# A change to a kernel

A Trainium2 kernel in raw Bass. Each change is traced through the code before it is run; then its result is given, and at the end why.

## The inputs

From the reference program:

~~~python
D_MODEL = 1024
BATCH = 1
SEQ = 1024
DEPTH = 1
N_HEADS = 8
HEAD_DIM = 64
ATTN_WIDTH = N_HEADS * HEAD_DIM
IDX_HEADS = 8
IDX_DIM = 64
INDEX_TOPK_MAX = 256
CONV_WIDTH = 512
CONV_GROUPS = 8
CONV_K = 3
N_BRANCHES = 2
D_FF = 2816
FFN_CONV_K = 3
Q_BLOCK = 64
EPS = 1e-6
kernel_name = "hybrid_gated_dsa_shortconv_convffn"
SPLIT_SIZES = (
    ATTN_WIDTH,
    ATTN_WIDTH,
    ATTN_WIDTH,
    IDX_HEADS * IDX_DIM,
    IDX_DIM,
    IDX_HEADS,
    CONV_WIDTH,
    CONV_WIDTH,
    CONV_WIDTH,
    N_BRANCHES * D_MODEL,
)
IN_COLS = sum(SPLIT_SIZES)
_drawn_inputs = setup_inputs
def setup_inputs(seed: int = 0) -> dict:
    key = jax.random.key(seed)
    ks = jax.random.split(key, 16)
    f32 = jnp.float32
    def nrm(k, shape, scale):
        return jax.random.normal(k, shape, f32) * scale
    return {
        "x": jax.random.normal(ks[0], (BATCH, SEQ, D_MODEL), f32),
        "norm_mix_g": 1.0 + nrm(ks[1], (DEPTH, D_MODEL), 0.02),
        "w_in": nrm(ks[2], (DEPTH, D_MODEL, IN_COLS), D_MODEL ** -0.5),
        "b_gate": nrm(ks[3], (DEPTH, N_BRANCHES * D_MODEL), 0.02),
        "w_attn_out": nrm(ks[4], (DEPTH, ATTN_WIDTH, D_MODEL), ATTN_WIDTH ** -0.5),
        "conv_w": nrm(ks[5], (DEPTH, CONV_K, CONV_WIDTH), CONV_K ** -0.5),
        "w_conv_out": nrm(ks[6], (DEPTH, CONV_WIDTH, D_MODEL), CONV_WIDTH ** -0.5),
        "w_o": nrm(ks[7], (DEPTH, D_MODEL, D_MODEL), D_MODEL ** -0.5),
        "norm_ffn_g": 1.0 + nrm(ks[8], (DEPTH, D_MODEL), 0.02),
        "w_up": nrm(ks[9], (DEPTH, D_MODEL, 2 * D_FF), D_MODEL ** -0.5),
        "ffn_conv_w": nrm(ks[10], (DEPTH, FFN_CONV_K, 2 * D_FF), FFN_CONV_K ** -0.5),
        "w_down": nrm(ks[11], (DEPTH, D_FF, D_MODEL), D_FF ** -0.5),
        "norm_final_g": 1.0 + nrm(ks[12], (D_MODEL,), 0.02),
    }
def setup_inputs(seed=0):
    import zlib
    import numpy as np
    out = dict(_drawn_inputs(seed))
    spreads = {}
    factors = {'b_gate': 8.0, 'norm_ffn_g': 4.434, 'norm_final_g': 2.894}
    for name, (base, spread) in spreads.items():
        noise = np.random.default_rng([zlib.crc32(name.encode()), seed]).standard_normal(out[name].shape)
        drawn = base * np.exp(spread * noise) if base else spread * noise
        out[name] = __import__('jax').numpy.asarray(drawn.astype(out[name].dtype))
    for name, factor in factors.items():
        out[name] = (out[name] * factor).astype(out[name].dtype)
    return out
~~~

## The kernel

This version passes the check below. Parts that the changes do not touch are left out, as marked.

~~~python
from contextlib import ExitStack, contextmanager
import numpy as np
import concourse.bass as bass
from concourse import mybir
P = 128
D = 1024
S = 1024
DT = D // P
ST = S // P
NH = 8
HD = 64
PT_ = NH * HD // P
# ... lines 13 to 22 left out
PAIRS = ST * PT_
# ... lines 24 to 28 left out
C_K = 33
C_V = 37
C_GA = 41
# ... lines 32 to 42 left out
MASKED = -1e30
# ... lines 44 to 47 left out
def s_names(w):
    return [("s", w, 0), ("s", w, 1)] if wide(w) else [("s", w)]
def pt_names(w):
    return [("pt", w, 0), ("pt", w, 1)] if wide(w) else [("pt", w)]
DOTS = [(t, h) for t in range(2, ST) for h in range(NH)]
# ... lines 53 to 62 left out
def tickets():
# ... lines 64 to 72 left out
    order += [("ga", 0), ("vt", PT_ - 1)] + [("ga", e) for e in range(1, DT)]
    order += s_names(0) + s_names(1)
    for w in range(PAIRS + 1):
        t, p = divmod(w, PT_)
        a, b = (pt_names(w) if w < PAIRS else []), (s_names(w + 2) if w + 2 < PAIRS else [])
# ... lines 78 to 102 left out
def build(nc, xT, wts, consts, outT, bc_dram, ga_dram):
# ... lines 104 to 108 left out
    scale = float(HD) ** -0.5
    iw_scale = float(NH) ** -0.5 * float(HD) ** -0.5
    KB = 1024
    base = 16512
    X = base
    Q = X + 64 * KB
    M = Q + 80 * KB
    W = M + 18 * KB
    G = W + 28 * KB
    Z = G + 8 * KB
    def at(name, shape, dt, where):
        return nc.alloc_sbuf_tensor_at(name, [P, *shape], dt, offset=where)
    w_raw = at("w_raw", [3, 8, P], f32, W)
    w_hi = at("w_hi", [2, 8, P], f32r, W + 12 * KB)
    w_lo = at("w_lo", [2, 8, P], f32r, W + 20 * KB)
    stage = at("stage", [2, S], f32, G)
# ... lines 125 to 128 left out
    iw_tok = at("iw_tok", [ST, NH], f32, Z + 2304)
    negmax = at("negmax", [4], f32, Z + 2560)
    sums = at("sums", [2, NH], f32, Z + 2592)
    top8 = at("top8", [8], f32, Z + 2656)
    recips = at("recips", [2, NH], f32, Z + 2688)
    nrm_acc = at("nrm_acc", [S], f32, Z + 3 * KB)
    xn_hi = at("xn_hi", [DT, S], f32r, X)
    xn_lo = at("xn_lo", [DT, S], f32r, X + 32 * KB)
    x_in = at("x_in", [DT, S], f32, Q)
    nrm_wide = [at("nrm_wide0", [ST, P], f32, M + 2 * KB), at("nrm_wide1", [ST, P], f32, Q + 60 * KB)]
    rrms = [at("rrms0", [S], f32, M + 6 * KB), at("rrms1", [S], f32, Q + 56 * KB)]
    iq_raw = at("iq_raw", [2, S], f32, M + 10 * KB)
    iq_both = at("iq_both", [NH, S], f32r, Q + 48 * KB)
    iq_lo = at("iq_lo", [2, S], f32r, Q + 32 * KB)
    ik_hi = at("ik_hi", [S], f32r, Q + 40 * KB)
    ik_lo = at("ik_lo", [S], f32r, Q + 44 * KB)
    rel = at("rel", [2, S], f32, G)
    conv_h = at("conv_h", [CT, S], f32, Q)
    conv_c = at("conv_c", [CT, S], f32, Q + 16 * KB)
    conv_b = at("conv_b", [CT, S], f32, Q + 32 * KB)
# ... lines 149 to 164 stand in the diff
    at_lo = at("at_lo", [PT_, S], f32r, X + 48 * KB)
    gate_in = at("gate_in", [2, 2, S], f32, M)
    mg_hi = at("mg_hi", [DT, S], f32r, Q)
    mg_lo = at("mg_lo", [DT, S], f32r, Q + 32 * KB)
    h = at("h", [DT, S], f32, X)
    xm_hi = at("xm_hi", [DT, S], f32r, X + 32 * KB)
    xm_lo_parts = [at("xm_lo0", [4, S], f32r, Q + 64 * KB), at("xm_lo1", [4, S], f32r, M)]
    up_out = at("up_out", [2, S], f32, Q)
    ff_t = at("ff_t", [4, S], f32, Q + 8 * KB)
    u_hi = at("u_hi", [2, 2, S], f32r, Q + 24 * KB)
    u_lo = at("u_lo", [2, 2, S], f32r, Q + 40 * KB)
    result = at("result", [DT, S], f32, Q)
    ctx = ExitStack()
    with ctx:
        pair = [ctx.enter_context(nc.psum_tensor(f"pair{i}", [P, S], f32)) for i in range(4)]
        def sem(name):
            return ctx.enter_context(nc.semaphore(name))
        const_in = sem("const_in")
        x_loaded = [sem(f"x_loaded{d}") for d in range(DT)]
        w_loaded = [sem(f"w_loaded{s}") for s in range(3)]
        w_hi_done, w_lo_done = sem("w_hi_done"), sem("w_lo_done")
        out_ready = sem("out_ready")
        evacuated = [sem(f"evacuated{i}") for i in range(4)]
        fixed_ready, ident_zero = sem("fixed_ready"), sem("ident_zero")
        square_done, acc_done, newton = sem("square_done"), sem("acc_done"), sem("newton")
        var_done, sqrt_done, wide_done = sem("var_done"), sem("sqrt_done"), sem("wide_done")
        gained_hi, gained_lo, gained_used = sem("gained_hi"), sem("gained_lo"), sem("gained_used")
        x_scaled, xn_hi_done = sem("x_scaled"), sem("xn_hi_done")
        xn_lo_done = {"dve": sem("xn_lo_done_dve"), "pool": sem("xn_lo_done_pool")}
        iq_moved = [[sem(f"iq{p}_{what}_moved") for what in ("odd_hi", "odd_lo", "even_lo")] for p in range(PT_)]
        idx_scaled, idx_lo_done = sem("idx_scaled"), sem("idx_lo_done")
        ik_hi_done = sem("ik_hi_done")
        ik_copied = [sem("ik_hi_copied"), sem("ik_lo_copied")]
        iq_hi_done = sem("iq_hi_done")
        score_step, causal_done = sem("score_step"), sem("causal_done")
        topk_step, mask_done = sem("topk_step"), sem("mask_done")
        conv_step, conv_hi_done, conv_lo_done = sem("conv_step"), sem("conv_hi_done"), sem("conv_lo_done")
        gc_done, co_copied, bc_done = sem("gc_done"), sem("co_copied"), sem("bc_done")
# ... lines 203 to 208 stand in the diff
        rc_widened, at_scaled = sem("rc_widened"), sem("at_scaled")
        pt_hi_done, at_hi_done, at_lo_done = sem("pt_hi_done"), sem("at_hi_done"), sem("at_lo_done")
        gate_loaded = [sem("gate_loaded0"), sem("gate_loaded1")]
        merged, mg_hi_done, mg_lo_done = sem("merged"), sem("mg_hi_done"), sem("mg_lo_done")
        first_up_copied, first_up_scaled = sem("first_up_copied"), sem("first_up_scaled")
        tap2_done, tap1_done, tap0_done = sem("tap2_done"), sem("tap1_done"), sem("tap0_done")
        silu_done, ff_done, u_hi_done, u_lo_done = sem("silu_done"), sem("ff_done"), sem("u_hi_done"), sem("u_lo_done")
        result_gained = sem("result_gained")
        result_scaled = {"dve": sem("result_scaled_dve"), "pool": sem("result_scaled_pool")}
        out_stored = [sem("out_stored0"), sem("out_stored1")]
        block = ctx.enter_context(nc.Block())
        def wait_output(eng, name, more=0):
            eng.wait_ge(out_ready, U[name] + 1 + more)
# ... lines 222 to 227 left out
        def psum(name):
            return pair[PLACE[name][0]]
        def freed(name):
            return evacuated[PLACE[name][0]]
        def logits_of(w, a):
            n = (w // PT_ + 1) * P
            return (("s", w, a), slice(0, n)) if wide(w) else (("s", w), slice(a * HALF, a * HALF + n))
        def transposed(name):
            w = name[1]
            nk = w // PT_ + 1
            if wide(w):
                return w, psum(name)[:, 0:nk * P].rearrange("p (k q) -> p k q", q=P), \
                    lambda buf: buf[:, w % 2, 0:nk, name[2]]
            both = psum(name)[:].rearrange("p (a k q) -> p a k q", a=2, q=P)
# ... lines 242 to 247 left out
        last_of += [("ga", e) for e in range(8)] + [("ao", 2 * j + 1) for j in range(4)] + [("wo", e) for e in range(8)]
# ... lines 249 to 254 left out
        def _(sp):
            def load_chunk(c, lap=None):
                if c >= 3:
                    sp.wait_ge(w_lo_done, c - 2 + (0 if lap is None else 12 * lap))
                src = wts[c] if lap is None else wts[ds(c + 12 * lap, 1)].rearrange("a p n -> p (a n)")
                sp.dma_start(w_raw[:, c % 3].rearrange("p a b -> p (a b)"), src).then_inc(w_loaded[c % 3], 16)
            sp.dma_start(const[:], consts).then_inc(const_in, 16)
            for d in range(DT):
                if d < 2:
                    load_chunk(d)
                sp.dma_start(x_in[:, d], xT[d]).then_inc(x_loaded[d], 16)
            def move_queries(p):
                even, odd, low = iq_both[:, 2 * p].bitcast(f32), iq_both[:, 2 * p + 1].bitcast(f32), iq_lo[:, p % 2].bitcast(f32)
                sp.wait_ge(iq_hi_done, p + 1)
                sp.dma_start(odd[0:HD], even[HD:P]).then_inc(iq_moved[p][0], 16)
                sp.wait_ge(idx_lo_done, p + 2)
# ... lines 271 to 278 stand in the diff
                j, at_end = divmod(c - (C_GROUP + 2 + 5), 3)
                if at_end == 0 and 0 <= j < 4:
                    for e in (2 * j, 2 * j + 1):
                        sp.wait_ge(bc_done, e + 1)
                        sp.dma_start(bc_dram[e], conv_c[:, 2 + e % 2]).then_inc(bc_stored[e % 2], 16)
                e = c - (C_GA + 5)
# ... lines 285 to 290 stand in the diff
                sp.wait_ge(ga_stored[n], 16 * DT // 2)
            for e in range(DT):
                if e >= 2:
                    sp.wait_ge(merged, e - 1)
                sp.dma_start(gate_in[:, e % 2, 0], ga_dram[e]).then_inc(gate_loaded[e % 2], 16)
                sp.dma_start(gate_in[:, e % 2, 1], bc_dram[e]).then_inc(gate_loaded[e % 2], 16)
                if e == 1:
                    sp.wait_ge(at_scaled, ST - 1 + PT_)
                    for d in range(DT):
                        sp.dma_start(h[:, d], xT[d]).then_inc(x_loaded[d], 16)
            for c in range(C_AO + 5, C_FF + 6):
                load_chunk(c)
            with sp.Fori(0, 5) as i:
                for n in range(12):
                    load_chunk(C_FF + 6 + n, i)
            for d in range(DT):
                who = "dve" if d in result_of["dve"] else "pool"
                sp.wait_ge(result_scaled[who], result_of[who].index(d) + 1)
                sp.dma_start(outT[d], result[:, d]).then_inc(out_stored[d % 2], 16)
            for n in range(2):
                sp.wait_ge(out_stored[n], 16 * DT // 2)
        @block.tensor
        def _(pe):
# ... lines 314 to 316 left out
            def three(out, w_h, w_l, x_h, x_l, first, last):
                nc.tensor.matmul(out, w_h, x_h, start=first, stop=False)
                nc.tensor.matmul(out, w_h, x_l, start=False, stop=False)
                return nc.tensor.matmul(out, w_l, x_h, start=False, stop=last)
            def product(name, slot, blocks, x_h, x_l, each_k=None, between=None, used=None):
                both = [slice(0, HALF), slice(HALF, S)]
                def step(n, b, cols):
                    return three(psum(name)[:, cols], w_hi[:, slot, b], w_lo[:, slot, b],
                                 x_h(n)[:, cols], x_l(n)[:, cols], n == 0, n == len(blocks) - 1)
                if between is None:
                    for cols in both:
                        for n, b in enumerate(blocks):
                            if each_k is not None and cols == both[0]:
                                each_k(n)
                            last = step(n, b, cols)
                else:
                    for n, b in enumerate(blocks):
                        between(n)
                        if each_k is not None:
                            each_k(n)
                        for cols in both:
                            last = step(n, b, cols)
                        if used is not None and n < len(blocks) - 1:
                            last.then_inc(used, 1)
                last.then_inc(out_ready, 1)
            def chunk(c, names, x_h, x_l, each_k=None, lap=None, laps_psum=0, between=None, used=None):
                pe.wait_ge(w_lo_done, c + 1 + (0 if lap is None else 12 * lap))
                per = 8 // len(names)
                for n, name in enumerate(names):
                    take_pair(name, laps=laps_psum)
                    product(name, c % 2, range(n * per, (n + 1) * per), x_h, x_l, each_k, between, used)
            def norm_sum(n):
# ... lines 349 to 353 left out
                for t in range(ST):
                    last = nc.tensor.matmul(psum(name)[:, t:t + 1], nrm_acc[:, t * P:(t + 1) * P], ones[:, 0:1],
                                            start=True, stop=True)
                last.then_inc(out_ready, 1)
            def norm_spread(n):
# ... lines 359 to 361 left out
                for t in range(ST):
                    last = nc.tensor.transpose(psum(name)[:, t * P:(t + 1) * P], nrm_wide[min(n, 1)][:, t], ident[:])
                last.then_inc(out_ready, 1)
            def from_xn():
                return (lambda k: xn_hi[:, k]), (lambda k: xn_lo[:, k])
            def first_two(n, k):
# ... lines 368 to 370 left out
                for half in range(2):
                    cols = slice(half * HALF, (half + 1) * HALF)
                    last = three(psum(name)[:, cols], w_hi[:, n, k], w_lo[:, n, k],
                                 xn_hi[:, k, cols], xn_lo[:, k, cols], k == 0, k == DT - 1)
                if k == DT - 1:
                    last.then_inc(out_ready, 1)
# ... lines 377 to 386 left out
            chunk(C_IQ + 1, [("iq", 1)], *from_xn(), between=lambda n: norm_spread(0) if n == 5 else None)
            chunk(C_IQ + 2, [("iq", 2)], *from_xn())
            take_pair("iw_tok")
            pe.wait_ge(idx_scaled, 1)
            for t in range(ST):
                last = nc.tensor.transpose(psum("iw_tok")[:, t * NH:(t + 1) * NH],
                                           stage[HD:HD + NH, 0, t * P:(t + 1) * P], ident[HD:HD + NH, HD:HD + NH])
            last.then_inc(out_ready, 1)
            chunk(C_IQ + 3, [("iq", 3)], *from_xn(), between=lambda k: None, used=gained_used)
            for s in ik_copied:
                pe.wait_ge(s, 16)
            def dots(t, hh):
# ... lines 399 to 403 left out
                for k0 in range(0, (t + 1) * P, HALF):
                    cols = slice(k0, min(k0 + HALF, (t + 1) * P))
                    q = iq_both[:, hh, t * P:(t + 1) * P]
                    nc.tensor.matmul(psum(name)[:, cols], q, ik_hi[:, cols], start=True, stop=False)
                    last = nc.tensor.matmul(psum(name)[:, cols], q, ik_lo[:, cols], start=False, stop=True)
                last.then_inc(out_ready, 1)
            for n in range(3 * CT):
                def between(k):
                    for d in dots_before(n, k):
                        dots(*d)
                chunk(C_CONV + n, [("conv", n)], *from_xn(),
                      each_k=xn_ready if n == 0 else None, between=between if n < MIXED else None)
            for j in range(4):
                chunk(C_GROUP + 3 * j, [("gc", 2 * j)], *from_xn())
                chunk(C_GROUP + 3 * j + 1, [("gc", 2 * j + 1)], *from_xn())
                chunk(C_GROUP + 3 * j + 2, [("co", 2 * j), ("co", 2 * j + 1)],
                      lambda k: cv_hi[:, k], lambda k: cv_lo[:, k],
                      each_k=(lambda k: pe.wait_ge(conv_lo_done, k + 1)) if j == 0 else None)
            for p in range(PT_):
                chunk(C_Q + p, [("q", p)], *from_xn())
            for p in range(PT_):
                chunk(C_K + p, [("k", p)], *from_xn())
            def v_transposes(p):
                take_pair(("vt", p))
                wait_evacuated(pe, ("v", p))
                for t in range(ST):
                    last = nc.tensor.transpose(psum(("vt", p))[:, t * P:(t + 1) * P],
                                               stage[:, 0, t * P:(t + 1) * P], ident[:])
                last.then_inc(out_ready, 1)
            for p in range(PT_):
                chunk(C_V + p, [("v", p)], *from_xn())
                if p:
# ... lines 436 to 456 stand in the diff
                name = pt_names(w)[a if wide(w) else 0]
                c0 = 0 if wide(w) else a * HALF
                if wide(w) or a == 0:
                    take_pair(name)
                pe.wait_ge(exp_done, 2 * w + a + 1)
                for kb in range(w // PT_ + 1):
                    last = nc.tensor.transpose(psum(name)[:, c0 + kb * P:c0 + (kb + 1) * P],
                                               probs[:, w % 2, a, kb * P:(kb + 1) * P], ident[:])
                if wide(w) or a == 1:
                    last.then_inc(out_ready, 1)
            def probs_times_v(w):
                t, p = divmod(w, PT_)
                take_pair(("o", w))
                for name in pt_names(w):
                    wait_evacuated(pe, name)
                for kb in range(t + 1):
                    last = three(psum(("o", w))[:, 0:2 * P], v_hi[:, kb, p * P:(p + 1) * P],
                                 v_lo[:, kb, p * P:(p + 1) * P],
                                 pt_hi[:, w % 2, kb].rearrange("p a q -> p (a q)"),
                                 pt_lo[:, w % 2, kb].rearrange("p a q -> p (a q)"), kb == 0, kb == t)
                last.then_inc(out_ready, 1)
            def reciprocals(t):
                name = ("sums", t)
                take_pair(name)
                pe.wait_ge(rc_widened, t + 1)
# ... lines 482 to 488 stand in the diff
                    logits(w, a)
            for w in range(PAIRS + 1):
                if w < PAIRS and wide(w):
                    for a in range(2):
                        transpose_probs(w, a)
                        if w + 2 < PAIRS:
                            logits(w + 2, a)
                elif w < PAIRS:
                    for a in range(2):
                        transpose_probs(w, a)
                    for a in range(2):
# ... lines 500 to 504 left out
                if w == PAIRS - 1:
                    reciprocals(ST - 1)
            for j in range(4):
                chunk(C_AO + j, [("ao", 2 * j), ("ao", 2 * j + 1)], lambda k: at_hi[:, k], lambda k: at_lo[:, k],
                      each_k=(lambda k: pe.wait_ge(at_lo_done, k + 1)) if j == 0 else None)
            for e in range(DT):
                chunk(C_WO + e, [("wo", e)], lambda k: mg_hi[:, k], lambda k: mg_lo[:, k],
                      each_k=(lambda k: pe.wait_ge(mg_lo_done, k + 1)) if e == 0 else None)
            def up(g, m, c, more=None, laps=0):
                chunk(c + m, [("up", g, m)], lambda k: xm_hi[:, k], xm_lo,
                      each_k=(lambda k: pe.wait_ge(gained_lo, DT + k + 1)) if g == 0 and m == 0 else None,
                      lap=more, laps_psum=laps)
            def down(g, c, more=None, laps=0):
                pe.wait_ge(u_lo_done, 2 * g + 2 + (0 if more is None else 4 * more))
                for n in range(2):
                    chunk(c + n, [("dn", g, 4 * n + e) for e in range(4)],
# ... lines 521 to 536 left out
        def _(act):
            A = nc.scalar
            def split(c, lap=None):
# ... lines 540 to 542 left out
                A.copy(w_hi[:, c % 2], w_raw[:, c % 3]).then_inc(w_hi_done, 1)
            def square(n, d, src):
                if DT * n + d >= 2:
                    act.wait_ge(acc_done, DT * n + d - 1)
                A.activation(stage[:, d % 2], src[:, d], ACT.Square).then_inc(square_done, 1)
            def gained(d, src, g0, hi):
                A.activation(hi[:, d], src[:, d], ACT.Copy, scale=const[:, g0 + d:g0 + d + 1]).then_inc(gained_hi, 1)
            def sqrt(n):
                act.wait_ge(var_done, n + 1)
                A.activation(small[:, 8:16], small[:, 0:8], ACT.Sqrt).then_inc(sqrt_done, 1)
            def spread(n):
                wait_output(act, f"n{n}_bc")
                A.copy(rrms[min(n, 1)][:], psum(f"n{n}_bc")[:]).then_inc(freed(f"n{n}_bc"), 1)
# ... lines 556 to 567 left out
            A.copy(stage[0:HD + NH, 0], psum("ikw")[0:HD + NH]).then_inc(freed("ikw"), 1)
            wait_output(act, ("iq", 0))
            A.copy(stage[:, 1], psum(("iq", 0))[:]).then_inc(freed(("iq", 0)), 1)
# ... lines 571 to 575 left out
            A.copy(ik_hi[0:HD], stage[0:HD, 0]).then_inc(ik_hi_done, 1)
            act.wait_ge(idx_scaled, 2)
            A.copy(iq_both[:, 0], stage[:, 1]).then_inc(iq_hi_done, 1)
            act.wait_ge(ik_hi_done, 1)
            act.dma_start(ik_hi[HD:P].bitcast(f32), ik_hi[0:HD].bitcast(f32)).then_inc(ik_copied[0], 16)
            act.wait_ge(idx_lo_done, 1)
            act.dma_start(ik_lo[HD:P].bitcast(f32), ik_lo[0:HD].bitcast(f32)).then_inc(ik_copied[1], 16)
            for p in range(1, PT_):
                if p == PT_ - 1:
                    for d in range(DT):
# ... lines 586 to 590 left out
                        A.copy(xn_hi[:, d], x_in[:, d]).then_inc(xn_hi_done, 1)
# ... lines 592 to 594 left out
                A.copy(iq_both[:, 2 * p], iq_raw[:, p % 2]).then_inc(iq_hi_done, 1)
            def relu(t, hh):
                name, n, number = ("dots", t, hh), (t + 1) * P, NH * (t - 2) + hh
# ... lines 598 to 600 left out
                A.activation(rel[:, hh % 2, 0:n], psum(name)[:, 0:n], ACT.Relu).then_inc(freed(name), 1)
            after(C_IQ + PT_ - 1)
            def conv_hi(p):
                act.wait_ge(conv_step, 5 * (p + 1))
                A.copy(cv_hi[:, p], conv_b[:, p]).then_inc(conv_hi_done, 1)
            for n in range(3 * CT):
                p, which = divmod(n, 3)
# ... lines 608 to 610 left out
                A.copy((conv_h, conv_c, conv_b)[which][:, p], psum(("conv", n))[:]).then_inc(freed(("conv", n)), 1)
# ... lines 612 to 614 left out
            for j in range(4):
                for n in range(2):
# ... lines 617 to 622 left out
                    A.activation(conv_c[:, n], psum(("gc", e))[:], ACT.Sigmoid,
                                 bias=const[:, T_BIAS + DT + e:T_BIAS + DT + e + 1]).then_inc(freed(("gc", e)), 1)
# ... lines 625 to 628 left out
                for n in range(2):
                    e = 2 * j + n
                    wait_output(act, ("co", e))
                    if e >= 2:
                        act.wait_ge(bc_stored[e % 2], 16 * (e // 2))
                    A.copy(conv_c[:, 2 + n], psum(("co", e))[:]).then_inc(freed(("co", e)), 1)
                after(C_GROUP + 3 * j + 2)
            for p in range(PT_):
                wait_output(act, ("q", p))
                if p == 0:
                    for n in range(2):
                        act.wait_ge(bc_stored[n], 16 * DT // 2)
                A.copy(q_raw[:, p], psum(("q", p))[:]).then_inc(freed(("q", p)), 1)
                after(C_Q + p)
# ... lines 643 to 673 stand in the diff
                if e >= 2:
                    act.wait_ge(ga_stored[e % 2], 16 * (e // 2))
# ... lines 676 to 687 stand in the diff
                if wide(w) or a == 1:
                    wait_evacuated(act, logits_of(w, a)[0])
                else:
                    act.wait_ge(first_max_done, w + 1)
                if t >= 2 and p == 0 and a == 0:
                    act.wait_ge(recip_done, t - 1)
                k, c = 2 * (w % 2) + a, 2 * p + a
                A.activation(x, x, ACT.Exp, scale=-1.0, bias=negmax[:, k:k + 1],
                             accum_out=sums[:, t % 2, c:c + 1]).then_inc(exp_done, 1)
            def probs_hi(name):
                w, src, place = transposed(name)
                wait_output(act, name)
                if w >= 2:
                    wait_output(act, ("o", w - 2))
                A.copy(place(pt_hi), src).then_inc(pt_hi_done, 1)
            def outputs(w):
                t, p = divmod(w, PT_)
                name = ("o", w)
                wait_output(act, name)
                cols = slice(t * P, (t + 1) * P)
                A.copy(q_raw[0:HD, p, cols], psum(name)[0:HD, 0:P])
                A.copy(q_raw[HD:P, p, cols], psum(name)[HD:P, P:2 * P]).then_inc(freed(name), 1)
            def reciprocals(t):
                wait_output(act, ("sums", t))
                if t >= 2:
                    act.wait_ge(at_scaled, t - 1)
                A.copy(rc_tok[:, t % 2].rearrange("p a b -> p (a b)"),
                       psum(("sums", t))[:, 0:PT_ * P]).then_inc(freed(("sums", t)), 1)
# ... lines 716 to 722 stand in the diff
                if w >= 2:
                    outputs(w - 2)
                if w == PAIRS:
                    reciprocals(ST - 1)
                    attention_hi(0)
                    attention_hi(1)
                if PT_ <= w < PAIRS and w % PT_ == 1:
                    reciprocals(w // PT_ - 1)
                names = pt_names(w) if w < PAIRS else []
                for n in range(2):
                    if n < len(names):
                        probs_hi(names[n])
                    if w + 1 < PAIRS:
                        exponentials(w + 1, n)
                if w % PT_ == 0 and w // PT_ + 1 < ST:
                    q_split(w // PT_ + 1)
            attention_hi(2)
            attention_hi(3)
            for e in range(DT):
                act.wait_ge(merged, e + 1)
                A.copy(mg_hi[:, e], stage[:, e % 2]).then_inc(mg_hi_done, 1)
# ... lines 744 to 756 left out
            def tap2(g, m, col, laps=0):
# ... lines 758 to 761 left out
                A.activation(ff_t[:, m], up_out[:, m % 2], ACT.Copy, scale=const[:, col]).then_inc(tap2_done, 1)
            def ffn_group(g, c, first=False, i=None):
# ... lines 764 to 766 left out
                for m in range(4):
# ... lines 768 to 772 left out
                    col = slice(col, col + 1) if i is None else ds(col + 24 * i, 1)
                    wait_output(act, ("up", g, m), 24 * j)
                    if first and m == 0:
                        A.copy(up_out[:, 0], psum(("up", 0, 0))[:]).then_inc(freed(("up", 0, 0)), 1)
# ... lines 777 to 784 left out
                    if m in (1, 3):
# ... lines 786 to 788 left out
                        A.activation(stage[:, m // 2], ff_t[:, m - 1], ACT.Silu).then_inc(silu_done, 1)
                    if m == 2:
                        ffn_hi(g, 0, groups, j)
            def ffn_hi(g, a, groups, j):
                act.wait_ge(ff_done, 2 * groups + a + 1)
                A.copy(u_hi[:, (g + 1) % 2, a], ff_t[:, 2 * a + 1]).then_inc(u_hi_done, 1)
# ... lines 795 to 805 left out
            for d in range(DT):
                wait_evacuated(act, ("dn", FT // 2 - 1, d))
                square(2, d, h)
                A.activation(result[:, d], h[:, d], ACT.Copy,
# ... lines 810 to 813 left out
        def _(pool):
            G_ = nc.gpsimd
            def lo(c, lap=None):
                pool.wait_ge(w_hi_done, c + 1 + (0 if lap is None else 12 * lap))
                G_.tensor_tensor(w_lo[:, c % 2], w_raw[:, c % 3], w_hi[:, c % 2].bitcast(f32),
                                 ALU.subtract).then_inc(w_lo_done, 1)
            G_.memset(ident[:], 0.0).then_inc(ident_zero, 1)
            G_.memset(ones[:], 1.0).then_inc(fixed_ready, 1)
            G_.memset(mask[:, 0:mask_at(2)], 0.0).then_inc(ident_zero, 1)
            pool.wait_ge(ident_zero, 2)
            G_.affine_select(out=ident[:], in_=ident[:], compare_op=ALU.not_equal, fill=1.0, base=0,
                             pattern=[[-1, P]], channel_multiplier=1).then_inc(fixed_ready, 1)
            for t in range(2):
                diag = mask[:, mask_at(t) + t * P:mask_at(t + 1)]
                last = G_.affine_select(out=diag, in_=diag, compare_op=ALU.is_ge, fill=MASKED, base=0,
                                        pattern=[[-1, P]], channel_multiplier=1)
            last.then_inc(fixed_ready, 1)
            for c in range(C_CONV + 1):
                lo(c)
            for d in xn_lo_of["pool"]:
                pool.wait_ge(xn_hi_done, d + 1)
                G_.tensor_tensor(xn_lo[:, d], x_in[:, d], xn_hi[:, d].bitcast(f32),
                                 ALU.subtract).then_inc(xn_lo_done["pool"], 1)
            def causal(t):
                pool.wait_ge(score_step, NH * (t - 1))
                diag = mask[:, mask_at(t) + t * P:mask_at(t + 1)]
                G_.affine_select(out=diag, in_=diag, compare_op=ALU.is_ge, fill=ACAUSAL, base=0,
                                 pattern=[[-1, P]], channel_multiplier=1).then_inc(causal_done, 1)
            for c in range(C_CONV + 1, C_GROUP + 4):
                lo(c)
                if C_CONV + 2 <= c < C_CONV + ST:
                    causal(c - C_CONV)
                if c in (C_CONV + 10, C_CONV + 13, C_GROUP + 2):
                    for p in {C_CONV + 10: (0,), C_CONV + 13: (1,), C_GROUP + 2: (2, 3)}[c]:
                        pool.wait_ge(conv_hi_done, p + 1)
                        G_.tensor_tensor(cv_lo[:, p], conv_b[:, p], cv_hi[:, p].bitcast(f32),
                                         ALU.subtract).then_inc(conv_lo_done, 1)
            for j in range(4):
                lo(C_GROUP + 3 * j + 4)
                for n in range(2):
                    e = 2 * j + n
                    wait_evacuated(pool, ("gc", e))
                    wait_evacuated(pool, ("co", e))
                    G_.tensor_tensor(conv_c[:, 2 + n], conv_c[:, 2 + n], conv_c[:, n],
                                     ALU.mult).then_inc(bc_done, 1)
                if j < 3:
                    lo(C_GROUP + 3 * j + 5)
                    lo(C_GROUP + 3 * j + 6)
            for c in range(C_GROUP + 14, C_K + 2):
                lo(c)
            for p in range(PT_):
# ... lines 865 to 871 stand in the diff
                wait_evacuated(pool, ("vt", p))
                G_.tensor_tensor(v_lo[:, :, p * P:(p + 1) * P],
                                 stage[:, 1].rearrange("p (t c) -> p t c", c=P),
                                 v_hi[:, :, p * P:(p + 1) * P].bitcast(f32), ALU.subtract).then_inc(v_lo_done, 1)
            for p in range(PT_):
                lo(C_V + p + 2)
                if p:
                    v_lo_part(p - 1)
            lo(C_GA + 2)
            v_lo_part(PT_ - 1)
            for c in range(C_GA + 3, C_AO + 2):
                lo(c)
            def widen(t):
# ... lines 885 to 887 left out
                G_.tensor_copy(rc_wide[:, t % 2].rearrange("p a (b c) -> p (a b) c", c=HD),
                               recips[:, t % 2].unsqueeze(2).to_broadcast([P, NH, HD])).then_inc(rc_widened, 1)
            def scale_outputs(t, pairs=slice(0, PT_)):
# ... lines 891 to 893 left out
                x = q_raw[:, pairs, t * P:(t + 1) * P]
                G_.tensor_tensor(x, x, rc_tok[:, t % 2, pairs], ALU.mult).then_inc(at_scaled, 1)
            for t in range(ST):
# ... lines 897 to 899 left out
            for p in range(PT_):
                scale_outputs(ST - 1, slice(p, p + 1))
            for c in range(C_AO + 2, C_FF + 6):
                lo(c)
            def u_lo_part(g, a, n):
                pool.wait_ge(u_hi_done, n)
                G_.tensor_tensor(u_lo[:, (g + 1) % 2, a], ff_t[:, 2 * a + 1], u_hi[:, (g + 1) % 2, a].bitcast(f32),
                                 ALU.subtract).then_inc(u_lo_done, 1)
# ... lines 908 to 918 left out
            for n, d in enumerate(result_of["pool"]):
                pool.wait_ge(result_gained, d + 1)
                wait_evacuated(pool, "n2_bc")
                G_.tensor_tensor(result[:, d], result[:, d], rrms[1][:], ALU.mult).then_inc(result_scaled["pool"], 1)
        @block.vector
        def _(dve):
# ... lines 925 to 930 left out
            def accumulate(n, d):
# ... lines 932 to 934 left out
                if d == 0:
                    if n:
                        wait_output(dve, f"n{n - 1}_sum")
                    V.tensor_copy(nrm_acc[:], stage[:, 0]).then_inc(acc_done, 1)
                else:
                    V.tensor_tensor(nrm_acc[:], nrm_acc[:], stage[:, d % 2], ALU.add).then_inc(acc_done, 1)
            def norm_rms(n):
# ... lines 942 to 946 left out
                V.tensor_scalar(v, psum(a)[:, 0:ST], 1.0 / D, EPS, ALU.mult, ALU.add).then_inc(freed(a), 1)
# ... lines 948 to 959 left out
                V.tensor_copy(nrm_wide[min(n, 1)][:], y.unsqueeze(2).to_broadcast([P, ST, P])).then_inc(wide_done, 1)
            def gained_low(n, d, src, g0, lo_part, hi):
                dve.wait_ge(gained_hi, DT * n + d + 1)
                V.scalar_tensor_tensor(lo_part, src[:, d], const[:, g0 + d:g0 + d + 1], hi[:, d].bitcast(f32),
                                       ALU.mult, ALU.subtract).then_inc(gained_lo, 1)
# ... lines 965 to 971 left out
            x = stage[0:HD + NH, 0]
            V.tensor_tensor(x, x, rrms[0][0:HD + NH], ALU.mult).then_inc(idx_scaled, 1)
            wait_evacuated(dve, ("iq", 0))
            V.tensor_tensor(stage[:, 1], stage[:, 1], rrms[0][:], ALU.mult).then_inc(idx_scaled, 1)
            def scale_iq(p):
# ... lines 977 to 979 left out
                V.tensor_tensor(iq_raw[:, p % 2], psum(("iq", p))[:], rrms[0][:], ALU.mult).then_inc(freed(("iq", p)), 1)
            def iq_low(p):
# ... lines 982 to 990 left out
                V.tensor_tensor(iq_lo[:, p % 2], iq_raw[:, p % 2] if p else stage[:, 1], hi,
                                ALU.subtract).then_inc(idx_lo_done, 1)
# ... lines 993 to 997 left out
            V.tensor_tensor(ik_lo[0:HD], stage[0:HD, 0], ik_hi[0:HD].bitcast(f32),
                            ALU.subtract).then_inc(idx_lo_done, 1)
# ... lines 1000 to 1006 left out
            def xn_low(d):
                dve.wait_ge(xn_hi_done, d + 1)
                V.tensor_tensor(xn_lo[:, d], x_in[:, d], xn_hi[:, d].bitcast(f32),
                                ALU.subtract).then_inc(xn_lo_done["dve"], 1)
# ... lines 1011 to 1016 left out
            V.tensor_scalar(iw_tok[:].rearrange("p t h -> p (t h)"), psum("iw_tok")[:, 0:ST * NH], iw_scale, None,
                            ALU.mult).then_inc(freed("iw_tok"), 1)
# ... lines 1019 to 1062 left out
            convolve(0)
            convolve(1)
            topk_rounds(3, 11)
            convolve(2)
            convolve(3)
            topk_rounds(3, ROUNDS - 11)
            choose(3)
            topk_rounds(4, ROUNDS)
            choose(4)
            for t in range(5, ST):
                topk_rounds(t, ROUNDS)
                choose(t)
# ... lines 1075 to 1080 stand in the diff
                t = w // PT_
                n = (t + 1) * P
                name, cols = logits_of(w, a)
                wait_output(dve, name)
                if w >= 2:
                    wait_output(dve, pt_names(w - 2)[a if wide(w - 2) else 0])
                k = 2 * (w % 2) + a
                ins = V.tensor_tensor_reduce(out=probs[:, w % 2, a, 0:n], in0=psum(name)[:, cols],
                                             in1=mask[:, mask_at(t):mask_at(t + 1)], scale=-scale, scalar=3e38,
                                             op0=ALU.add, op1=ALU.min, accum_out=negmax[:, k:k + 1])
                if wide(w) or a == 1:
                    ins.then_inc(freed(name), 1)
                else:
                    ins.then_inc(first_max_done, 1)
            def probs_lo(name):
                w, src, place = transposed(name)
                dve.wait_ge(pt_hi_done, pt_number[name])
                V.tensor_tensor(place(pt_lo), src, place(pt_hi).bitcast(f32), ALU.subtract).then_inc(freed(name), 1)
            q_split(0)
# ... lines 1100 to 1102 left out
            for w in range(PAIRS):
                t, p = divmod(w, PT_)
                if p == PT_ - 1:
                    dve.wait_ge(exp_done, NH * (t + 1))
# ... lines 1107 to 1114 left out
                if p == 0 and t + 1 < ST:
                    q_split(t + 1)
            for p in range(PT_):
                dve.wait_ge(at_hi_done, p + 1)
                V.tensor_tensor(at_lo[:, p], q_raw[:, p], at_hi[:, p].bitcast(f32), ALU.subtract).then_inc(at_lo_done, 1)
            def merge_lo(e):
                dve.wait_ge(mg_hi_done, e + 1)
                V.tensor_tensor(mg_lo[:, e], stage[:, e % 2], mg_hi[:, e].bitcast(f32),
                                ALU.subtract).then_inc(mg_lo_done, 1)
            for e in range(DT):
# ... lines 1125 to 1128 left out
                V.tensor_tensor(stage[:, e % 2], psum(("ao", e))[:], gate_in[:, e % 2, 0],
                                ALU.mult).then_inc(freed(("ao", e)), 1)
                wait_evacuated(dve, ("ao", e))
                V.tensor_tensor(stage[:, e % 2], stage[:, e % 2], gate_in[:, e % 2, 1], ALU.add).then_inc(merged, 1)
# ... lines 1133 to 1135 left out
            def add_to_h(name, e, more=0):
                wait_output(dve, name, more)
                V.tensor_tensor(h[:, e], psum(name)[:], h[:, e], ALU.add).then_inc(freed(name), 1)
# ... lines 1139 to 1150 left out
            def conv_taps(g, m, groups, i=None):
# ... lines 1152 to 1156 left out
                if i is not None or g or m:
# ... lines 1158 to 1160 left out
                    V.tensor_tensor(src, psum(("up", g, m))[:], rrms[1][:], ALU.mult).then_inc(freed(("up", g, m)), 1)
# ... lines 1162 to 1167 left out
            def gate_times_value(g, a, groups, i=None):
                dve.wait_ge(silu_done, 2 * groups + a + 1)
                dve.wait_ge(tap0_done, 4 * groups + 2 * a + 2)
                V.tensor_tensor(ff_t[:, 2 * a + 1], ff_t[:, 2 * a + 1], stage[:, a], ALU.mult).then_inc(ff_done, 1)
# ... lines 1172 to 1196 left out
def pack(w_in, w_attn_out, w_conv_out, w_o, w_up, w_down):
# ... lines 1198 to 1200 left out
    ikw[:, 0:HD] = w_in[:, IK0:IK0 + HD]
    ikw[:, HD:HD + NH] = w_in[:, IW0:IW0 + NH]
# ... lines 1203 to 1250 left out
~~~

## The check

Each version is built for the chip and then run in the instruction-level simulator with its race detector on. The run must end, and the outputs must be finite and agree with the reference within bounds. A version can fail by a data race, a semaphore race, a deadlock, NaN or inf, wrong values, a read of memory that it has not written, or a refusal by the build. The simulator fills memory that was never written with NaN and refuses most reads of bytes that still belong to an earlier tile.

## Change 1, to the kernel above

~~~diff
--- before.py
+++ after.py
@@ -149,16 +149,17 @@
     cv_hi = at("cv_hi", [CT, S], f32r, Q + 48 * KB)
     cv_lo = at("cv_lo", [CT, S], f32r, Q + 64 * KB)
     q_raw = at("q_raw", [PT_, S], f32, Q)
-    k_hi = at("k_hi", [PT_, S], f32r, Q + 16 * KB)
-    k_lo = at("k_lo", [PT_, S], f32r, Q + 32 * KB)
+    k_both = at("k_both", [NH, S], f32r, Q + 16 * KB)
+    k_lo = at("k_lo", [2, S], f32r, G)
     v_hi = at("v_hi", [ST, NH * HD], f32r, Q + 48 * KB)
     v_lo = at("v_lo", [ST, NH * HD], f32r, Q + 64 * KB)
     mask = at("mask", [ST * (ST + 1) // 2 * P], f32, M)
-    probs = at("probs", [2, 2, S], f32, X)
-    qs_hi = at("qs_hi", [2, PT_, P], f32r, X + 16 * KB)
-    qs_lo = at("qs_lo", [2, PT_, P], f32r, X + 20 * KB)
-    rc_wide = at("rc_wide", [2, PT_, P], f32, X + 24 * KB)
-    rc_tok = at("rc_tok", [2, PT_, P], f32, X + 28 * KB)
+    qs_twice = at("qs_twice", [2, PT_, 2, P], f32r, X)
+    qs_hi = at("qs_hi", [2, PT_, P], f32r, X + 8 * KB)
+    qs_lo = at("qs_lo", [2, PT_, P], f32r, X + 12 * KB)
+    probs = at("probs", [2, 2, S], f32, X + 16 * KB)
+    rc_wide = at("rc_wide", [2, PT_, P], f32, G)
+    rc_tok = at("rc_tok", [2, PT_, P], f32, G + 4 * KB)
     pt_hi = at("pt_hi", [2, ST, 2, P], f32r, X + 32 * KB)
     pt_lo = at("pt_lo", [2, ST, 2, P], f32r, X + 48 * KB)
     at_hi = at("at_hi", [PT_, S], f32r, X + 32 * KB)
@@ -203,6 +204,9 @@
         bc_stored = [sem("bc_stored0"), sem("bc_stored1")]
         ga_stored = [sem("ga_stored0"), sem("ga_stored1")]
         k_staged, k_lo_done, v_staged, v_lo_done = sem("k_staged"), sem("k_lo_done"), sem("v_staged"), sem("v_lo_done")
+        k_moved = [[sem(f"k{p}_{what}_moved") for what in ("odd_hi", "even_lo", "odd_lo")] for p in range(PT_)]
+        q_moved = [[sem(f"q_moved{parity}_{n}") for n in range(4)] for parity in range(2)]
+        xn_used = sem("xn_used")
         qs_hi_done, qs_lo_done = sem("qs_hi_done"), sem("qs_lo_done")
         first_max_done = sem("first_max_done")
         exp_done, recip_done = sem("exp_done"), sem("recip_done")
@@ -271,8 +275,26 @@
                 sp.dma_start(odd[HD:P], low[HD:P]).then_inc(iq_moved[p][1], 16)
                 sp.wait_ge(iq_moved[p][0], 16)
                 sp.dma_start(even[HD:P], low[0:HD]).then_inc(iq_moved[p][2], 16)
+            def move_keys(p):
+                sp.wait_ge(k_lo_done, p + 1)
+                k_even, k_odd = k_both[:, 2 * p].bitcast(f32), k_both[:, 2 * p + 1].bitcast(f32)
+                low = k_lo[:, p % 2].bitcast(f32)
+                sp.dma_start(k_odd[HD:P], k_even[HD:P]).then_inc(k_moved[p][0], 16)
+                sp.dma_start(k_odd[0:HD], low[HD:P]).then_inc(k_moved[p][2], 16)
+                sp.wait_ge(k_moved[p][0], 16)
+                sp.dma_start(k_even[HD:P], low[0:HD]).then_inc(k_moved[p][1], 16)
+            def move_tile_queries(t):
+                sp.wait_ge(qs_hi_done, t + 1)
+                if t >= 2:
+                    wait_output(sp, s_names(PT_ * (t - 1) - 1)[-1])
+                for n in range(4):
+                    a, half = divmod(n, 2)
+                    sp.dma_start(qs_twice[half * HD:half * HD + HD, t % 2, :, a].bitcast(f32),
+                                 qs_hi[a * HD:a * HD + HD, t % 2].bitcast(f32)).then_inc(q_moved[t % 2][n], 16)
             for c in range(2, C_AO + 5):
                 load_chunk(c)
+                if 0 <= c - (C_K + 5) < PT_:
+                    move_keys(c - (C_K + 5))
                 if c in (6, 7, 8):
                     for p in {6: (0, 1), 7: (2,), 8: (3,)}[c]:
                         move_queries(p)
@@ -285,6 +307,10 @@
                 if 0 <= e < DT:
                     wait_evacuated(sp, ("ga", e))
                     sp.dma_start(ga_dram[e], stage[:, e % 2]).then_inc(ga_stored[e % 2], 16)
+                    if e == DT - 2:
+                        move_tile_queries(0)
+            for t in range(1, ST):
+                move_tile_queries(t)
             wait_evacuated(sp, s_names(PAIRS - 1)[-1])
             for n in range(2):
                 sp.wait_ge(bc_stored[n], 16 * DT // 2)
@@ -436,21 +462,27 @@
                     v_transposes(p - 1)
             chunk(C_GA, [("ga", 0)], *from_xn())
             v_transposes(PT_ - 1)
-            for e in range(1, DT):
+            for e in range(1, DT - 1):
                 chunk(C_GA + e, [("ga", e)], *from_xn())
+            chunk(C_GA + DT - 1, [("ga", DT - 1)], *from_xn(), between=lambda k: None, used=xn_used)
             def logits(w, a):
                 t, p = divmod(w, PT_)
                 r = slice(HD * a, HD * a + HD)
                 name, c = logits_of(w, a)
-                if a == 0:
+                if p == 0 and a == 0:
                     pe.wait_ge(qs_lo_done, t + 1)
+                    for s in q_moved[t % 2]:
+                        pe.wait_ge(s, 16 * (t // 2 + 1))
+                if t == 0:
+                    for s in k_moved[p]:
+                        pe.wait_ge(s, 16)
                 if wide(w) or a == 0:
                     take_pair(name)
                 for k0 in range(0, (t + 1) * P, HALF):
                     k1 = min(k0 + HALF, (t + 1) * P)
-                    last = three(psum(name)[:, c.start + k0:c.start + k1],
-                                 qs_hi[r, t % 2, p], qs_lo[r, t % 2, p],
-                                 k_hi[r, p, k0:k1], k_lo[r, p, k0:k1], True, True)
+                    out = psum(name)[:, c.start + k0:c.start + k1]
+                    nc.tensor.matmul(out, qs_twice[:, t % 2, p, a], k_both[:, 2 * p + a, k0:k1], start=True, stop=False)
+                    last = nc.tensor.matmul(out, qs_lo[r, t % 2, p], k_both[r, 2 * p + a, k0:k1], start=False, stop=True)
                 if wide(w) or a == 1:
                     last.then_inc(out_ready, 1)
             def transpose_probs(w, a):
@@ -482,7 +514,6 @@
                 for p in range(PT_):
                     last = nc.tensor.transpose(psum(name)[:, p * P:(p + 1) * P], rc_wide[:, t % 2, p], ident[:])
                 last.then_inc(out_ready, 1)
-            pe.wait_ge(k_lo_done, PT_)
             pe.wait_ge(v_lo_done, PT_)
             for w in range(2):
                 for a in range(2):
@@ -643,31 +674,45 @@
             for p in range(PT_):
                 wait_output(act, ("k", p))
                 if p >= 2:
-                    act.wait_ge(k_lo_done, p - 1)
+                    for s in k_moved[p - 2]:
+                        act.wait_ge(s, 16)
                 A.copy(stage[:, p % 2], psum(("k", p))[:]).then_inc(k_staged, 1)
-                A.copy(k_hi[:, p], psum(("k", p))[:]).then_inc(freed(("k", p)), 1)
+                A.copy(k_both[:, 2 * p], psum(("k", p))[:]).then_inc(freed(("k", p)), 1)
                 after(C_K + p)
             def v_split(p):
                 wait_output(act, ("vt", p))
                 src = psum(("vt", p))[:].rearrange("p (t c) -> p t c", c=P)
                 if p:
                     act.wait_ge(v_lo_done, p)
+                else:
+                    for s in k_moved[3]:
+                        act.wait_ge(s, 16)
                 A.copy(stage[:, 1], psum(("vt", p))[:]).then_inc(v_staged, 1)
                 A.copy(v_hi[:, :, p * P:(p + 1) * P], src).then_inc(freed(("vt", p)), 1)
             for p in range(PT_):
                 wait_output(act, ("v", p))
                 if p == 0:
-                    act.wait_ge(k_lo_done, PT_)
+                    for s in k_moved[2]:
+                        act.wait_ge(s, 16)
                 else:
                     wait_output(act, ("vt", p - 1))
                 A.copy(stage[:, 0], psum(("v", p))[:]).then_inc(freed(("v", p)), 1)
                 after(C_V + p)
                 if p:
                     v_split(p - 1)
+            def q_split(t):
+                if t >= 2:
+                    for s in q_moved[t % 2]:
+                        act.wait_ge(s, 16 * (t // 2))
+                    act.wait_ge(qs_lo_done, t - 1)
+                A.copy(qs_hi[:, t % 2], q_raw[:, :, t * P:(t + 1) * P]).then_inc(qs_hi_done, 1)
             for e in range(DT):
                 if e == 1:
                     v_split(PT_ - 1)
                     act.wait_ge(v_lo_done, PT_)
+                if e == DT - 1:
+                    act.wait_ge(xn_used, 4)
+                    q_split(0)
                 wait_output(act, ("ga", e))
                 if e == 0:
                     wait_output(act, ("vt", PT_ - 1))
@@ -676,12 +721,6 @@
                 A.activation(stage[:, e % 2], psum(("ga", e))[:], ACT.Sigmoid,
                              bias=const[:, T_BIAS + e:T_BIAS + e + 1]).then_inc(freed(("ga", e)), 1)
                 after(C_GA + e)
-            def q_split(t):
-                if t == 0:
-                    wait_output(act, ("ga", DT - 1))
-                else:
-                    wait_output(act, s_names(PT_ * (t - 1))[-1])
-                A.copy(qs_hi[:, t % 2], q_raw[:, :, t * P:(t + 1) * P]).then_inc(qs_hi_done, 1)
             def exponentials(w, a):
                 t, p = divmod(w, PT_)
                 x = probs[:, w % 2, a, 0:(t + 1) * P]
@@ -716,7 +755,6 @@
             def attention_hi(p):
                 act.wait_ge(at_scaled, ST + p)
                 A.copy(at_hi[:, p], q_raw[:, p]).then_inc(at_hi_done, 1)
-            q_split(0)
             exponentials(0, 0)
             exponentials(0, 1)
             for w in range(PAIRS + 2):
@@ -865,7 +903,7 @@
                 lo(C_K + p + 2)
                 pool.wait_ge(k_staged, p + 1)
                 wait_evacuated(pool, ("k", p))
-                G_.tensor_tensor(k_lo[:, p], stage[:, p % 2], k_hi[:, p].bitcast(f32),
+                G_.tensor_tensor(k_lo[:, p % 2], stage[:, p % 2], k_both[:, 2 * p].bitcast(f32),
                                  ALU.subtract).then_inc(k_lo_done, 1)
             def v_lo_part(p):
                 pool.wait_ge(v_staged, p + 1)
@@ -1075,6 +1113,8 @@
             dve.wait_ge(mask_done, ST - 2)
             def q_split(t):
                 dve.wait_ge(qs_hi_done, t + 1)
+                if t >= 2:
+                    wait_output(dve, s_names(PT_ * (t - 1) - 1)[-1])
                 V.tensor_tensor(qs_lo[:, t % 2], q_raw[:, :, t * P:(t + 1) * P], qs_hi[:, t % 2].bitcast(f32),
                                 ALU.subtract).then_inc(qs_lo_done, 1)
             def masked_max(w, a):
~~~

### Trace

1. Hunks in order.
- Layout: `k_both` replaces `k_hi`/`k_lo`; `k_lo` becomes `[2, S]` at G; `qs_twice` is new at X; `qs_hi`, `qs_lo`, `probs` shift in X; `rc_wide` and `rc_tok` move to G and G+4K.
- Semaphores: `k_moved` (12), `q_moved` (8), `xn_used`.
- sync: `move_keys`, `move_tile_queries`, and their call sites.
- tensor: last `ga` chunk increments `xn_used`; `logits` uses two matmuls; the `k_lo_done` wait goes.
- scalar: K staging, `v_split` and V waits change; `q_split` moves and is rewritten; two old calls go.
- gpsimd: `k_lo` subtract targets. vector: `q_split` gains a wait.

2. Bytes. `k_both` is 8*1024*4 = 32 KiB, Q+16K to Q+48K, the old `k_hi`+`k_lo` range, ending where `v_hi` starts. `qs_twice` is 2*4*2*128*4 = 8 KiB at X, `qs_hi` X+8K..12K, `qs_lo` X+12K..16K, `probs` X+16K..32K. `rc_wide` and `rc_tok` are 4 KiB each and fill G..G+8K. That is exactly `stage` (`[2, S]`, 8 KiB at G), and also the new `k_lo`. Who still uses `stage` is taken up in steps 3 and 7.

3. K staging. For p=0 the scalar engine writes `stage[:, 0]` and `k_both[:, 0]`; gpsimd waits `k_staged` 1 and `wait_evacuated(pool, ("k", p))`, then subtracts in place, since `k_lo[:, 0]` and `stage[:, 0]` share addresses element for element. At p=2, `for s in k_moved[p - 2]` holds the restaging until all three DMAs reading `k_lo[:, 0]` land; p=3 does so for slot 1. V at p=0 writes `stage[:, 0]` after `k_moved[2]`, and `v_split(0)` writes `stage[:, 1]` after `k_moved[3]`. Every reuse of the two slots in this phase is held.

4. `move_keys(p)`. After `k_lo_done` p+1 the odd slot gets hi of the odd head in 64..127 and lo of the odd head in 0..63; after `k_moved[p][0]`, the even slot's upper half is overwritten with lo of the even head. gpsimd's read of that half precedes `k_lo_done`. Could this deadlock? `move_keys(0)` sits after `load_chunk(38)`, which needs `w_lo_done` 36, lo(35), issued on gpsimd just before k_lo(0). Scalar p=2 waits on `k_moved[0]`, and chunk 38 was not needed for that. Through p=3, `load_chunk(41)` needs lo(38), again just before k_lo(3). The body of `after` is left out, but no printed wait closes a cycle.

5. Arithmetic of `logits`. `qs_twice[:, t%2, p, a]` holds q_hi of head a in both halves: n=0..3 gives (a, half) = (0,0),(0,1),(1,0),(1,1). The K=128 matmul sums q_hi*k_hi + q_hi*k_lo; the second adds `qs_lo[r]` times `k_both[r, 2p+a]`, which is hi for a=0 in 0..63 and hi for a=1 in 64..127. The same three terms as before, with start then stop into one bank in TensorE order. Operands are f32r in SBUF, output PSUM, at most 512 columns. The values agree.

6. Query slots. `q_split(0)` waits `xn_used` 4; the last chunk increments after k=0..6, seven times, so 4 covers k=0..3, `xn_hi` bytes X..X+16K. That covers `qs_hi`, `qs_lo` and `qs_twice`. `probs` at X+16K is written by vector only after a logits output, queued on TensorE after that whole chunk; the Trainium skill's TensorE page says MATMULs complete in program order. For t=2: scalar waits `q_moved[0]` 16 and `qs_lo_done` 1; sync waits the output of w=3; vector waits the same. For t=7: `q_moved[1]` 48, `qs_lo_done` 6, output of w=23. TensorE waits 16*(7//2+1) = 64. Increments for t+2 start only after tile t's waits were met, so no threshold is ambiguous. `move_tile_queries(0)` at c=52 needs `qs_hi_done` 1, which needs only four steps of chunk 48, loaded already. No cycle.

7. G after the gates. The stores read it: `sp.dma_start(ga_dram[e], stage[:, e % 2]).then_inc(ga_stored[e % 2], 16)`. Store e=6 reads G..G+4K, e=7 reads G+4K..G+8K. The new writers are gpsimd's `G_.tensor_copy(rc_wide[:, t % 2]...)` at t=0, bytes G..G+2K, and scalar's `A.copy(rc_tok[:, t % 2]...)` at w=5, bytes G+4K..G+6K. Does any wait see stores 6 and 7 complete first? Scalar's `act.wait_ge(ga_stored[e % 2], 16 * (e // 2))` reaches 48 at e=6 and e=7, which covers e=4 and e=5 at most. Only `sp.wait_ge(ga_stored[n], 16 * DT // 2)`, value 64, covers the last two, and it stands on sync after `wait_evacuated(sp, s_names(PAIRS - 1)[-1])`, the last logits. widen(0) comes far earlier.

8. Is there an indirect order? widen(0) needs tile 0's reciprocals, hence its exponentials, hence logits, hence `q_moved[0]` 16. Those DMAs are issued on sync after store 6. Tile 1's `q_moved[1]` DMAs are issued after store 7, and scalar writes `rc_tok` at w=5 after exponentials of tile 1. So both stores are issued earlier on the same queue. The Trainium skill's DMA page says completion is not FIFO per issuing engine and that only the completion semaphore orders dependent work. It does say a semaphore increment lands after earlier writes of the same SDMA engine, but the moves span 64 partitions and the store 128, and the page warns that a later k-smaller DMA says nothing about the other engines. Here both would use 16, yet that rests on how the transfers were split, and no semaphore wait states it. The kernel itself waits on `k_moved[p][0]` between two sync DMAs with such a conflict.

9. Could the left-out three lines of `widen` hold that wait? They are unchanged, and before the change `rc_wide` lay at X+24K, over `xn_hi`, where no gate store was in the way. Their content is not printed; no printed line gives the order, and the diff adds none.

10. Tail of G. `merged` writes into `stage` follow `ao` outputs, which follow all `at_lo`, thus all `at_scaled` reads of `rc_tok`. `h` loads over X wait `at_scaled` ST-1+PT_. Both close.

11. Ranking. Arithmetic, slots and deadlock check out. The one open place is `rc_wide`/`rc_tok` over `stage` while gate stores 6 and 7 have no observed completion. If the detector credits queue order, the version passes; by semaphores alone, gpsimd's `rc_wide` write against store 6 is met first. A data race is the likelier forecast.

Verdict before the run: it fails with a data race (chance of passing: 36 in 100).

### Result

The version passed the check.

## Why change 1 passed

A near version failed with a data race:

~~~text
RaceCondition: Serialization hazard (Pool instruction with Q7 core 4 reading SBUF partitions 64-79 then Pool instruction with Q7 core 0 reading SBUF partitions 64-79): the earlier instruction is Pool instruction #70 and engine Pool is only synchronized with Pool instructions through #68 when the current instruction issues; two Q7 cores both reading, or both writing, the same 16 SBUF partitions at the same time can corrupt data and hang the Pool engine (seen on trn2 hardware). Make the Pool engine wait for the earlier instruction's completion before it issues the current one.
Earlier instruction:
[cut]
~~~

From that version to this one (the hunks that bear on the fault; 2 others are left out):

~~~diff
--- before.py
+++ after.py
@@ -277,9 +277,11 @@
                 sp.dma_start(even[HD:P], low[0:HD]).then_inc(iq_moved[p][2], 16)
             def move_keys(p):
-                sp.wait_ge(k_lo_done, 2 * p + 2)
+                sp.wait_ge(k_lo_done, p + 1)
                 k_even, k_odd = k_both[:, 2 * p].bitcast(f32), k_both[:, 2 * p + 1].bitcast(f32)
                 low = k_lo[:, p % 2].bitcast(f32)
-                sp.dma_start(k_even[HD:P], low[0:HD]).then_inc(k_moved[p][0], 16)
-                sp.dma_start(k_odd[0:HD], low[HD:P]).then_inc(k_moved[p][1], 16)
+                sp.dma_start(k_odd[HD:P], k_even[HD:P]).then_inc(k_moved[p][0], 16)
+                sp.dma_start(k_odd[0:HD], low[HD:P]).then_inc(k_moved[p][2], 16)
+                sp.wait_ge(k_moved[p][0], 16)
+                sp.dma_start(k_even[HD:P], low[0:HD]).then_inc(k_moved[p][1], 16)
             def move_tile_queries(t):
                 sp.wait_ge(qs_hi_done, t + 1)
@@ -675,6 +678,5 @@
                         act.wait_ge(s, 16)
                 A.copy(stage[:, p % 2], psum(("k", p))[:]).then_inc(k_staged, 1)
-                A.copy(k_both[0:HD, 2 * p], psum(("k", p))[0:HD])
-                A.copy(k_both[HD:P, 2 * p + 1], psum(("k", p))[HD:P]).then_inc(freed(("k", p)), 1)
+                A.copy(k_both[:, 2 * p], psum(("k", p))[:]).then_inc(freed(("k", p)), 1)
                 after(C_K + p)
             def v_split(p):
@@ -902,8 +904,6 @@
                 pool.wait_ge(k_staged, p + 1)
                 wait_evacuated(pool, ("k", p))
-                for a in range(2):
-                    r = slice(HD * a, HD * a + HD)
-                    G_.tensor_tensor(k_lo[r, p % 2], stage[r, p % 2], k_both[r, 2 * p + a].bitcast(f32),
-                                     ALU.subtract).then_inc(k_lo_done, 1)
+                G_.tensor_tensor(k_lo[:, p % 2], stage[:, p % 2], k_both[:, 2 * p].bitcast(f32),
+                                 ALU.subtract).then_inc(k_lo_done, 1)
             def v_lo_part(p):
                 pool.wait_ge(v_staged, p + 1)
~~~

The place that could most easily have broken is the Pool subtract for `k_lo`. It now reads `G_.tensor_tensor(k_lo[:, p % 2], stage[:, p % 2], k_both[:, 2 * p].bitcast(f32), ALU.subtract)`. All operands start at partition 0, like `lo(c)` just before, so each Q7 core meets only its own 16 partitions.

The near version looped over `r = slice(HD * a, HD * a + HD)`. At `a = 1` the operands start at partition 64, so core 0 reads 64-79, which core 4 reads in a full-width instruction. The a=0 half uses only cores 0 to 3, so the earlier instruction, #70, is likely the preceding `lo(C_K + p + 2)`. Pool was synchronized only through #68. The deciding rule, from the message and the settled core count, is that two Q7 cores both reading, or both writing, the same 16 partitions need a completion wait or an explicit drain between their instructions.

The full-width subtract needs both hi halves in `k_both[:, 2 * p]`. `A.copy(k_both[:, 2 * p], psum(("k", p))[:])` supplies them and DMAs place the odd head. `sp.wait_ge(k_moved[p][0], 16)` keeps the upper half from being overwritten before it is copied out; removing it is not run.

On a chip. No chip run of this version is shown, and a pass in the simulator leaves that open.

The trace in hindsight. Step 8 went wrong: it asked for a completion wait on the stores themselves and read "completion is not FIFO per issuing engine" too widely. The hazard is store reads of `stage` before later writes. The DMA page says that, within one queue of an engine, a later descriptor's completion guarantees that earlier ones have finished reading. Its example of a later k = 1 DMA does not fit: 64 and 128 partitions both give k = 16, on the same rings, if the DRAM side's outer dim is also 128. Full `q_moved` counts therefore cover the reads of store 6 before `rc_wide`, and of store 7 before `rc_tok`, along the chain that step 8 itself traced. Whether the detector credits this chain or another wait is not shown.

Step 3 said only that gpsimd "subtracts in place"; no step compared Pool start partitions, the fault that the near version had. Step 8's remark on `k_moved[p][0]` is true of the code: the first DMA reads `k_even[HD:P]`, the last one overwrites it, and this wait orders the two. It does not show that the stores need a wait of their own, because the full `q_moved` counts already stand between them and the later writes.

Two small counts in the trace are also off. Step 3 has three DMAs reading `k_lo[:, 0]`, but only two read it; the one that increments `k_moved[p][0]` reads `k_both`. Step 1 has two old calls removed from scalar, but the diff removes one, `q_split(0)`. Neither changes the forecast.

To carry over. When an elementwise Pool instruction is split by partition range, count cores from each operand's start and compare with the unsynchronized Pool instruction before it. When a buffer is reused after a DMA read, check whether a later full completion on the same rings already covers that read.
